# A change to a kernel

A Trainium2 kernel in raw Bass. Each change is traced through the code before it is run; then its result is given, and at the end why.

## The inputs

From the reference program:

~~~python
D_MODEL = 1024
BATCH = 1
SEQ = 1024
DEPTH = 1
EPS = 1e-6
RWKV_HEADS = 8
RWKV_HEAD_DIM = 64
D_RWKV = RWKV_HEADS * RWKV_HEAD_DIM
DECAY_LORA = 64
AAA_LORA = 64
GATE_LORA = 128
LN_X_EPS = 64e-5
MLA_HEADS = 8
QK_NOPE_DIM = 64
QK_ROPE_DIM = 32
QK_HEAD_DIM = QK_NOPE_DIM + QK_ROPE_DIM
V_HEAD_DIM = 64
D_MLA = MLA_HEADS * V_HEAD_DIM
Q_LORA = 256
KV_LORA = 128
ROPE_THETA = 10000.0
Q_BLOCK = 128
RWKV_COLS = 3 * D_RWKV + DECAY_LORA + AAA_LORA + GATE_LORA
MLA_COLS = Q_LORA + KV_LORA + QK_ROPE_DIM
N_BRANCHES = 2
D_IN = RWKV_COLS + MLA_COLS + N_BRANCHES * D_MODEL
D_BRANCH = 512
N_GROUPS = 4
EXPERTS_PER_GROUP = 8
N_EXPERTS = N_GROUPS * EXPERTS_PER_GROUP
TOP_K = 2
D_EXPERT = 256
kernel_name = "hybrid_rwkv7_mla_hmoe_adaln_block"
~~~

The reference program's inputs, by name, type and shape:

~~~text
x: float32 [1, 1024, 1024]
c: float32 [1, 1024]
positions: int32 [1, 1024]
w_ada: float32 [1, 1024, 6144]
b_ada: float32 [1, 6144]
g_norm_mix: float32 [1, 1024]
w_in: float32 [1, 1024, 4256]
mu_shift: float32 [1, 1792]
w0: float32 [1, 512]
w_decay_up: float32 [1, 64, 512]
a0: float32 [1, 512]
w_a_up: float32 [1, 64, 512]
w_g_up: float32 [1, 128, 512]
k_k: float32 [1, 512]
k_a: float32 [1, 512]
r_k: float32 [1, 8, 64]
ln_x_w: float32 [1, 512]
ln_x_b: float32 [1, 512]
g_q_a: float32 [1, 256]
w_uq: float32 [1, 256, 768]
g_kv_a: float32 [1, 128]
w_ukv: float32 [1, 128, 1024]
q_norm: float32 [1, 96]
k_norm: float32 [1, 96]
w_branch: float32 [1, 2, 512, 1024]
w_out: float32 [1, 1024, 1024]
g_norm_ffn: float32 [1, 1024]
w_router_group: float32 [1, 1024, 4]
b_router_group: float32 [1, 4]
w_router_expert: float32 [1, 1024, 32]
b_router_expert: float32 [1, 32]
w_e_gate: float32 [1, 32, 1024, 256]
w_e_up: float32 [1, 32, 1024, 256]
w_e_down: float32 [1, 32, 256, 1024]
~~~

## The kernel

This version passes the check below. Parts that the changes do not touch are left out, as marked.

~~~python
import math
from contextlib import ExitStack, contextmanager
import numpy as np
import concourse.bass as bass
from concourse import mybir
P = 128
D = 1024
SEQ = 1024
KD = D // P
NT = SEQ // P
EPS = 1e-6
HEADS = 8
N = 64
D_RWKV = HEADS * N
CT = D_RWKV // P
# ... lines 16 to 20 left out
QKD = 96
# ... lines 22 to 27 left out
SURE = 2 * SEQ // P
CHUNK = 64
# ... lines 30 to 37 left out
AX = mybir.AxisListType
# ... lines 39 to 107 left out
    for _ in range(3):
# ... lines 109 to 120 left out
def build(nc, x, c, w_ada, b_ada, g_norm_mix, g_norm_ffn, w_decay_up, w_a_up, w_g_up, g_q_a, w_uq, g_kv_a,
# ... lines 122 to 130 left out
    y_dram = nc.dram_tensor("expert_rows", (NBLK * P, D), f32, kind="Internal").ap()
    ctx = ExitStack()
    with ctx:
        def sb(st, name, shape, dt=f32):
            return st.enter_context(nc.sbuf_tensor(name, shape, dt))
# ... lines 136 to 145 left out
        def sem(st, name):
            taken.append(st.enter_context(nc.semaphore(name)))
            return taken[-1]
        def sems(st, *names):
            return [sem(st, n) for n in names]
# ... lines 151 to 158 left out
                    def _(pool):
                        for s_ in taken:
                            pool.sem_clear(s_)
                taken.clear()
        ps = ctx.enter_context(nc.psum_tensor("ps", [P, 8, 512], f32))
# ... lines 164 to 169 left out
        YTM = sb(ctx, "YTM", [P, CT, SEQ])
# ... lines 171 to 180 left out
        def C(name):
            a, b = CONST[name]
            return cst[:, a:b]
# ... lines 184 to 240 left out
                def _(sp):
                    sp.dma_start(ccol[:], c[0].rearrange("(p k) -> p k", k=KD)).then_inc(c_in, 16)
                    for b in range(CH):
                        sp.dma_start(wbuf[:, b], w_ada_v[:, :, b * 512:(b + 1) * 512]).then_inc(w_in_s[b], 16)
                    for dst, src in ((brow, b_ada[:, 0:2 * D]), (gmix, g_norm_mix)):
                        sp.dma_start(dst[:], src.broadcast_to(list(dst.shape))).then_inc(b_in, 16)
                    sp.dma_start(cst[:], consts).then_inc(const_in, 16)
                    sp.dma_start(pc[:], pcol).then_inc(const_in, 16)
                    sp.wait_ge(const_in, 32)
                @block.scalar
                def _(act):
                    act.wait_ge(c_in, 16)
                    nc.scalar.activation(csig[:], ccol[:], ACT.Sigmoid).then_inc(c_sig, 1)
                @block.vector
                def _(dve):
                    link = Chain(dve, dch)
                    dve.wait_ge(c_sig, 1)
                    link(nc.vector.tensor_tensor(csig[:], csig[:], ccol[:], ALU.mult))
                    nc.vector.tensor_copy(crep[:], csig[:].unsqueeze(2).broadcast_to([P, KD, P])).then_inc(c_rep, 1)
                    dve.wait_ge(b_in, 32)
                    for b in range(CH):
                        dve.wait_ge(mod_mm, b + 1)
                        cols = slice(b * 512, (b + 1) * 512)
                        nc.vector.tensor_tensor(mod[:, cols], ps[:, b], brow[:, cols], ALU.add).then_inc(mod_ev, 1)
                    dve.wait_ge(mod_ev, CH)
                    nc.vector.scalar_tensor_tensor(SC_M, SC_M, 1.0, gmix[:], ALU.add, ALU.mult).then_inc(dch, 1)
                @block.tensor
                def _(pe):
                    pe.wait_ge(c_rep, 1)
                    for b in range(CH):
                        pe.wait_ge(w_in_s[b], 16)
                        for k in range(KD):
                            m = nc.tensor.matmul(ps[:, b], crep[:, k], wbuf[:, b, k],
                                                 start=(k == 0), stop=(k == KD - 1))
                        m.then_inc(mod_mm, 1)
# ... lines 276 to 283 left out
        with phase() as st:
# ... lines 285 to 304 left out
            with nc.Block() as block:
# ... lines 306 to 435 left out
                def _(pe):
# ... lines 437 to 461 left out
                    def column_tile(b):
                        for n in range(2):
                            at = slice(n * 512, (n + 1) * 512)
# ... lines 465 to 485 left out
        with phase() as st:
# ... lines 487 to 497 left out
            with nc.Block() as block:
                @block.sync
                def _(sp):
                    sp.dma_start(wup[0:64], w_decay_up[0]).then_inc(up_in, 16)
                    sp.dma_start(wup[64:128], w_a_up[0]).then_inc(up_in, 16)
                    sp.dma_start(sel[:], norm_sel).then_inc(sel_in, 16)
                    sp.wait_ge(up_in, 32)
                    sp.wait_ge(sel_in, 16)
                @block.gpsimd
                def _(pool):
                    nc.gpsimd.memset(lw_pad[:, CT * SEQ:], 0.0)
                @block.scalar
                def _(act):
# ... lines 511 to 516 left out
                    for c_ in range(CT):
                        act.wait_ge(up_mm, 2 * c_ + 1)
                        nc.scalar.activation(lw[:, c_], ps[:, 0:2].rearrange("p a n -> p (a n)"), ACT.Sigmoid,
                                             bias=PC("w0", c_)).then_inc(dec, 1)
                        act.wait_ge(up_mm, 2 * c_ + 2)
                        nc.scalar.activation(aa[:, c_], ps[:, 2:4].rearrange("p a n -> p (a n)"), ACT.Sigmoid,
                                             bias=PC("a0", c_)).then_inc(a_done, 1)
# ... lines 524 to 576 left out
        with phase() as st:
# ... lines 578 to 593 left out
            S = sb(st, "S", [P, 2, CT, N])
# ... lines 595 to 620 left out
            with nc.Block() as block:
                @block.gpsimd
                def _(pool):
# ... lines 624 to 632 left out
                    for j in range(NT):
# ... lines 634 to 643 left out
                        for ch in range(2):
                            end = ex[:, 0, :, (ch + 1) * CHUNK - 1:(ch + 1) * CHUNK]
# ... lines 646 to 670 left out
                def _(act):
                    def exponentials():
                        nc.scalar.activation(ex[:, 2:4], ex[:, 2:4], ACT.Exp, scale=DECAY).then_inc(sm["ex"], 1)
                        nc.scalar.activation(ex[:, 0], cum[:], ACT.Exp, scale=DECAY).then_inc(sm["ex"], 1)
                        nc.scalar.activation(ex[:, 1], cum[:], ACT.Exp, scale=-DECAY).then_inc(sm["ex"], 1)
                    act.wait_ge(sm["pre"], 2)
                    exponentials()
                    for j in range(NT):
# ... lines 679 to 681 left out
                        nc.scalar.activation(tok[:].rearrange("p a c n -> p (a c n)"),
                                             ps[:, 1:4].rearrange("p a n -> p (a n)"), ACT.Copy).then_inc(sm["tok"], 1)
# ... lines 684 to 704 left out
                        for c_ in range(2):
# ... lines 706 to 708 left out
                            nc.scalar.activation(S[:, 1 - c_].rearrange("p c n -> p (c n)"), ps[:, 6 + c_, 0:CT * N],
                                                 ACT.Copy).then_inc(sm["st_ev"], 1)
                @block.vector
                def _(dve):
# ... lines 713 to 722 left out
                    def exponents(before):
                        nc.vector.tensor_tensor(ex[:, 2], cum[:], before, ALU.subtract).then_inc(sm["pre"], 1)
                        end = chunks(cum[:])[:, :, CHUNK - 1:CHUNK]
# ... lines 726 to 730 left out
                    for j in range(NT):
# ... lines 732 to 750 left out
                        for g in range(2):
                            for hp in range(2):
                                wait("pair", 2 * g + hp + 1)
# ... lines 754 to 787 left out
                def _(pe):
                    pe.wait_ge(init, 1 + CT)
                    pe.sem_inc(over, 1)
                    for j in range(NT):
# ... lines 792 to 795 left out
                                m = nc.tensor.transpose(ps[:, bank, c_ * P:(c_ + 1) * P], src[:, c_], C("ident"))
# ... lines 797 to 810 left out
                        for c_ in range(CT):
# ... lines 812 to 814 left out
                            for i, src in enumerate((bd, kd)):
                                for hp in range(2):
                                    half = slice(64 * hp, 64 * hp + 64)
                                    for rows in CHROWS:
                                        at = (c_ % 2) * 4 * CHUNK + i * 2 * CHUNK
# ... lines 820 to 823 left out
                                    if c_ % 2 and i:
                                        m.then_inc(sm["pair"], 1)
# ... lines 826 to 876 left out
                        for h in range(HEADS):
                            c_, half = head(h)
                            at = slice(c_ * N, (c_ + 1) * N)
# ... lines 880 to 885 left out
                        for c_ in range(CT):
                            at = slice(c_ * N, (c_ + 1) * N)
                            for ch, rows in enumerate(CHROWS):
                                for h in (2 * c_, 2 * c_ + 1):
                                    half = head(h)[1]
                                    nc.tensor.matmul(ps[half, 4 + ch, at], wu[rows, h, 0], tok_rows(0, h)[rows],
                                                     start=True, stop=True)
                            for ch, rows in enumerate(CHROWS):
                                for h in (2 * c_, 2 * c_ + 1):
                                    half = head(h)[1]
                                    nc.tensor.matmul(ps[half, 6 + ch, at], tok_rows(0, h)[rows], wu[rows, h, 1],
                                                     start=(c_ == 0), stop=False, skip_group_check=True)
                            for ch, rows in enumerate(CHROWS):
                                for h in (2 * c_, 2 * c_ + 1):
                                    half = head(h)[1]
# ... lines 901 to 903 left out
                        for c_ in range(CT):
                            for ch, rows in enumerate(CHROWS):
                                for h in (2 * c_, 2 * c_ + 1):
                                    half = head(h)[1]
# ... lines 908 to 912 left out
                        for ch in range(2):
                            if ch == 1:
                                wait("st_ev", 1)
                            for h in range(HEADS):
                                c_, half = head(h)
# ... lines 918 to 924 left out
                            for h in range(HEADS):
                                c_, half = head(h)
# ... lines 927 to 935 left out
        with phase() as st:
# ... lines 937 to 946 left out
            wg_in, cent, sq_s, var_s, root, yn, tr, gm, aff, fin, y_out, dch = sems(
# ... lines 948 to 950 left out
            with nc.Block() as block:
                @block.sync
                def _(sp):
                    sp.dma_start(wg[:], w_g_up[0]).then_inc(wg_in, 16)
                    rows2.load_bias(sp)
                    rows4.load_bias(sp)
                    for j in range(2):
                        sp.dma_start(gffn[QUARTERS[j]], g_norm_ffn[:, j * 512:(j + 1) * 512].broadcast_to([32, 512]))\
                          .then_inc(rows4.b_in, 16)
                    rows2.load(sp)
                    rows4.load(sp)
                    sp.wait_ge(fin, 2 * NT)
                    sp.dma_start(yr_dram, yT[:].rearrange("p c s -> p (c s)")).then_inc(y_out, 16)
                    rows2.store(sp, 1)
                    rows4.store(sp, 2)
                    sp.wait_ge(y_out, 16)
                @block.vector
                def _(dve):
                    link = Chain(dve, dch)
                    for t in range(NT):
# ... lines 971 to 976 left out
                        if t:
                            dve.wait_ge(sq_s, t)
                            nc.vector.tensor_reduce(var[:, (t - 1) * HEADS:t * HEADS], by_head(sq[:, (t - 1) % 2]),
                                                    AX.X, ALU.add).then_inc(var_s, 1)
                    dve.wait_ge(sq_s, NT)
                    nc.vector.tensor_reduce(var[:, (NT - 1) * HEADS:], by_head(sq[:, (NT - 1) % 2]),
                                            AX.X, ALU.add).then_inc(var_s, 1)
                    dve.wait_ge(var_s, NT)
                    nc.vector.tensor_scalar(var[:], var[:], 1.0 / N, LN_EPS, ALU.mult, ALU.add).then_inc(var_s, 1)
# ... lines 986 to 1006 left out
                    dve.wait_ge(rows4.done, 1)
                    nc.vector.scalar_tensor_tensor(rows4.row[0:64], rows4.row[0:64], 1.0, gffn[:], ALU.add, ALU.mult)\
                      .then_inc(rows4.done, 1)
                @block.gpsimd
                def _(pool):
                    rows2.replicate(nc.gpsimd)
                    rows4.replicate(nc.gpsimd)
                @block.scalar
                def _(act):
# ... lines 1016 to 1022 left out
                    for t in range(NT):
# ... lines 1024 to 1026 left out
                        for c_ in range(CT):
                            nc.scalar.activation(part[:, t % 2, c_], ps[:, t % 2, c_ * P:(c_ + 1) * P], ACT.Identity,
                                                 scale=PC("ln_w", c_), bias=PC("ln_b", c_)).then_inc(aff, 1)
                @block.tensor
                def _(pe):
# ... lines 1032 to 1034 left out
                    for t in range(NT):
# ... lines 1036 to 1039 left out
                        for c_ in range(CT):
                            m = nc.tensor.transpose(ps[:, t % 2, c_ * P:(c_ + 1) * P], yc[:, t, c_ * P:(c_ + 1) * P],
                                                    C("ident"))
# ... lines 1043 to 1059 left out
        QK, QB = 2 * HEADS, 3
        with ExitStack() as st5:
            qkT = sb(st5, "qkT", [P, QK, SEQ])
            vv = sb(st5, "vv", [P, NT, HEADS, N])
            with phase() as st:
                zm = sb(st, "zm5", [P, NT, MLA_COLS])
                wuq = sb(st, "wuq", [P, 2, HEADS * QKD])
                wukv = sb(st, "wukv", [P, HEADS * P])
                g_lat = sb(st, "g_lat", [P, Q_LORA + KV_LORA])
                g_row = sb(st, "g_row", [P, 2, QKD])
                gain = sb(st, "gain", [P, QK, QKD])
# ... lines 1071 to 1079 left out
                qk = sb(st, "qk", [P, QB, QK, QKD])
                sqk = sb(st, "sqk", [P, QK, QKD])
# ... lines 1082 to 1084 left out
                z_in, z_out, m_in, w_in5, lat, root, dch, ang_s, trig_s, zn_s, trl, trl_ev, up, q_ev, v_ev, k_ev, pe_ev, sq_s, \
                    ssn_s, nroot, nrm, gained, roped, trq, trq_a, trq_d, gain_s = sems(
                        st, "z_in", "z_out", "m_in", "w_in5", "lat", "root5", "dch5", "ang_s", "trig_s", "zn_s", "trl", "trl_ev", "up5",
                        "q_ev", "v_ev", "k_ev", "pe_ev", "sq_s5", "ssn_s", "nroot", "nrm", "gained", "roped", "trq",
                        "trq_a", "trq_d", "gain_s")
                with nc.Block() as block:
                    @block.sync
                    def _(sp):
                        sp.dma_start(zm[:].rearrange("p t n -> p (t n)"), zm_dram).then_inc(m_in, 16)
                        sp.dma_start(posi[:], pos).then_inc(m_in, 16)
                        sp.dma_start(g_row[:].rearrange("p a n -> p (a n)"),
                                     qk_gain.broadcast_to([P, 2 * QKD])).then_inc(m_in, 16)
                        sp.dma_start(g_lat[:, 0:Q_LORA], g_q_a.broadcast_to([P, Q_LORA])).then_inc(m_in, 16)
                        sp.dma_start(g_lat[:, Q_LORA:], g_kv_a.broadcast_to([P, KV_LORA])).then_inc(m_in, 16)
                        sp.dma_start(wuq[:], w_uq[0].rearrange("(k p) n -> p k n", p=P)).then_inc(w_in5, 16)
                        sp.dma_start(wukv[:], w_ukv[0]).then_inc(w_in5, 16)
                        sp.wait_ge(z_in, 1)
                        free = y_dram[SURE * P:].rearrange("(a b p) d -> a p b d", p=P, b=8)
                        for a_ in range(free.shape[0]):
                            sp.dma_start(free[a_], zrow[:].unsqueeze(1).broadcast_to([P, 8, D])).then_inc(z_out, 16)
                        sp.wait_ge(z_out, 16 * free.shape[0])
                    @block.gpsimd
                    def _(pool):
# ... lines 1108 to 1116 stand in the diff
                                pool.wait_ge(trq, 4 * (t - QB + 1))
                            nc.gpsimd.tensor_copy(
                                qk[:, t % QB, HEADS:, N:QKD],
                                zm[:, t, Q_LORA + KV_LORA:].unsqueeze(1).broadcast_to([P, HEADS, ROPE])).then_inc(pe_ev, 1)
                        rope_keys(0)
                        for t in range(NT):
                            if t + 1 < NT:
                                rope_keys(t + 1)
                            pool.wait_ge(nrm, t + 1)
                            nc.gpsimd.tensor_tensor(qk[:, t % QB], qk[:, t % QB], gain[:], ALU.mult)\
                              .then_inc(gained, 1)
                    @block.scalar
                    def _(act):
                        act.wait_ge(m_in, 80)
                        n = 0
                        for t in range(NT):
                            for i, (a, b) in enumerate(((0, Q_LORA), (Q_LORA, Q_LORA + KV_LORA))):
# ... lines 1134 to 1136 left out
                                nc.scalar.activation(junk[:, 0:b - a], zm[:, t, a:b], ACT.Square,
                                                     accum_out=sl[:, i, t:t + 1]).then_inc(lat, 1)
# ... lines 1139 to 1143 left out
                        def latents_out(t):
                            act.wait_ge(trl, t + 1)
                            nc.scalar.activation(znT[:, t % 2].rearrange("p a n -> p (a n)"), ps[:, t % 2, 0:3 * P],
                                                 ACT.Copy).then_inc(trl_ev, 1)
                        def queries_out(t):
# ... lines 1149 to 1151 left out
                            nc.scalar.activation(qk[:, t % QB, 0:HEADS].rearrange("p (a h) n -> p a (h n)", a=2),
                                                 ps[:, 2:4, 0:4 * QKD], ACT.Copy).then_inc(q_ev, 1)
# ... lines 1154 to 1159 left out
                        def values_out(t):
                            kv = ps[:, 4:6].rearrange("p a n -> p (a n)").rearrange("p (h n) -> p h n", n=P)
                            nc.scalar.activation(vv[:, t], kv[:, :, N:P], ACT.Copy).then_inc(v_ev, 1)
# ... lines 1163 to 1170 left out
                        for t in range(NT):
# ... lines 1172 to 1177 left out
                            for g in (0, 2):
                                act.wait_ge(trq, 4 * t + g + 1)
                                nc.scalar.activation(qkT[0:QKD, 4 * g:4 * g + 4, t * P:(t + 1) * P],
                                                     ps[0:QKD, 6 + g % 2].rearrange("p (h n) -> p h n", h=4), ACT.Copy)\
                                   .then_inc(trq_a, 1)
                    @block.vector
                    def _(dve):
# ... lines 1185 to 1189 left out
                        link(nc.vector.tensor_tensor(ang[:], posf[:].unsqueeze(2).broadcast_to([P, NT, 16]),
# ... lines 1191 to 1217 left out
                        def keys_out(t):
# ... lines 1219 to 1222 left out
                            nc.vector.tensor_copy(qk[:, t % QB, HEADS:, 0:N], kv[:, :, 0:N]).then_inc(k_ev, 1)
                        def mean_squares(t):
                            dve.wait_ge(sq_s, t + 1)
                            nc.vector.tensor_reduce(ssn[:, t], sqk[:], AX.X, ALU.add).then_inc(ssn_s, 1)
# ... lines 1227 to 1238 left out
                        for t in range(NT):
                            b = t % QB
                            dve.wait_ge(nroot, t + 1)
                            link(nc.vector.reciprocal(ssn[:, t], ssn[:, t]))
                            nc.vector.tensor_tensor(qk[:, b], qk[:, b],
                                                    ssn[:, t].unsqueeze(2).broadcast_to([P, QK, QKD]), ALU.mult)\
# ... lines 1245 to 1256 left out
                            for i in range(2):
                                tri = trig[:, i, t].unsqueeze(1).broadcast_to([P, QK, 16])
                                for j in range(2):
                                    link(nc.vector.tensor_tensor(rot[:, i, j], qk[:, b, :, N + 16 * j:N + 16 * j + 16],
                                                                 tri, ALU.mult))
                            nc.vector.tensor_tensor(qk[:, b, :, N:N + 16], rot[:, 1, 0], rot[:, 0, 1],
                                                    ALU.subtract).then_inc(roped, 1)
                            nc.vector.tensor_tensor(qk[:, b, :, N + 16:QKD], rot[:, 1, 1], rot[:, 0, 0],
# ... lines 1265 to 1270 left out
                    def _(pe):
                        pe.wait_ge(w_in5, 32)
                        def latent_transposes(t):
# ... lines 1274 to 1276 left out
                            for i in range(3):
                                m = nc.tensor.transpose(ps[:, t % 2, i * P:(i + 1) * P],
                                                        zn[:, t % 2, i * P:(i + 1) * P], C("ident"))
                            m.then_inc(trl, 1)
                        def up_projections(t):
# ... lines 1282 to 1286 left out
                            for i in range(2):
                                for k in range(2):
                                    nc.tensor.matmul(ps[:, 2 + i, 0:4 * QKD], znT[:, t % 2, k],
                                                     wuq[:, k, i * 4 * QKD:(i + 1) * 4 * QKD],
# ... lines 1291 to 1295 left out
                        for t in range(2):
                            latent_transposes(t)
                            up_projections(t)
                        for t in range(NT):
                            if t + 2 < NT:
                                latent_transposes(t + 2)
                                up_projections(t + 2)
                            pe.wait_ge(roped, 2 * t + 2)
                            for g in range(4):
                                done = trq_d if g % 2 else trq_a
                                if 2 * t + g // 2:
                                    pe.wait_ge(done, 2 * t + g // 2)
                                for i in range(4):
                                    m = nc.tensor.transpose(ps[0:QKD, 6 + g % 2, i * P:(i + 1) * P],
                                                            qk[:, t % QB, 4 * g + i], C("ident"))
# ... lines 1311 to 1327 stand in the diff
                        gate_weights(sp, 0, 0)
                        for j in range(KD // PIECE):
                            rows = slice(PIECE * j, PIECE * (j + 1))
                            sp.dma_start(hraw[:, 1, rows], h_pieces[:, rows]).then_inc(h_in7[j], 16)
# ... lines 1332 to 1441 stand in the diff
        with phase() as st:
            M = alias("M", [P, 2, KD, SEQ])
            G = sb(st, "G", [P, 2, KD, SEQ])
            hs = alias("hs", [P, 2, KD, SEQ])
            sb(st, "hraw_place", [P, 2, KD, SEQ])
            wh = alias("wh7", [P, 2, 1024])
            gt = sb(st, "gt7", [P, 2, 1024])[:, 0]
            wl = alias("wl7", [P, 2, 1024])
            sb(st, "wraw7_place", [P, 2, 1024])
            hh, hl = hs[:, 0], hs[:, 1]
            yl, yh = yr[:, 0:CT], yr[:, CT:2 * CT]
            ml, mh = M[:, 0], M[:, 1]
            vh = hs[:, 0, 0:CT]
            wo_l = hs[:, 1]
            def wo_h(k):
                return hs[:, 0, (k + CT) % KD]
            y_in, wo_in, gt_in, x_in7, w_hi, w_lo, h_hi, h_lo, y_hi, y_lo, v_hi, v_lo, g_mm, g_ev, b_mm, mer, m_add, \
                m_hi, m_lo, wo_hi, wo_lo, o_mm, o_ev, o_add = sems(
# ... lines 1460 to 1466 left out
            with nc.Block() as block:
                @block.sync
                def _(sp):
# ... lines 1470 to 1487 left out
                    sp.dma_start(gt, mod_dram[:, 2 * D:3 * D].broadcast_to([P, D])).then_inc(gt_in, 16)
                @block.tensor
                def _(pe):
                    def gate_tile(i, br, first):
                        pe.wait_ge(w_lo, 2 * i + (br + 1))
                        if not first:
                            pe.wait_ge(g_ev, 2 * i + (br - 1))
                        for k in range(KD):
                            if first and br == 0 and k % PIECE == 0:
                                pe.wait_ge(h_lo, k // PIECE + 1)
                            cols = slice(k * P, (k + 1) * P)
                            for n in range(2):
                                at = slice(n * 512, (n + 1) * 512)
                                m = three(ps[:, 4 * br + n], (wh[:, br, cols], wl[:, br, cols]),
                                          (hh[:, k, at], hl[:, k, at]), k, KD)
# ... lines 1503 to 1508 left out
                    def branch_tile(i, b, first):
                        pe.wait_ge(w_lo, 2 * i + (b + 1 + N_GATES))
                        for br, mov in enumerate(((yh, yl), (vh, v_lo7))):
                            if first:
# ... lines 1513 to 1517 left out
                            for n in range(2):
                                at = slice(n * 512, (n + 1) * 512)
# ... lines 1520 to 1530 left out
                    for t in range(NT):
                        if t >= 4:
                            pe.wait_ge(o_ev, t - 3)
                        rows = slice(t * P, (t + 1) * P)
                        for k in range(KD):
# ... lines 1536 to 1538 left out
                            for n in range(2):
                                at = slice(n * 512, (n + 1) * 512)
# ... lines 1541 to 1544 left out
                def _(act):
# ... lines 1546 to 1565 left out
                    for br in range(2):
                        gate(KD - 1, br)
                        if br:
                            high_part(vh, YTM[:]).then_inc(v_hi, 1)
# ... lines 1570 to 1589 left out
                def _(dve):
# ... lines 1591 to 1607 left out
                    low_part(v_lo7[:], YTM[:], vh).then_inc(v_lo, 1)
# ... lines 1609 to 1640 left out
                    for t in range(NT):
# ... lines 1642 to 1645 left out
                        nc.vector.tensor_tensor(tmp, flat(ps[:, 2 * (t % 4):2 * (t % 4) + 2]),
                                                gt, ALU.mult).then_inc(o_ev, 1)
                        dve.wait_ge(o_ev, t + 1)
                        nc.vector.tensor_tensor(x1[:, t], x1[:, t], tmp, ALU.add).then_inc(o_add, 1)
        with phase() as st:
# ... lines 1651 to 1666 left out
            both = sb(st, "both", [P, NT, NE])
# ... lines 1668 to 1674 left out
            mods, ssq, msq, root, h2_s, h2_mid, tr, tr_ev, lmm, lg_s, dch, ge, gx, mm8, z_s, plc, tb_s, x1_out = sems(
# ... lines 1676 to 1679 left out
            with nc.Block() as block:
                @block.sync
                def _(sp):
                    sp.dma_start(scf[:], mod_dram[:, 4 * D:5 * D].broadcast_to([P, D])).then_inc(mods, 16)
                    sp.dma_start(shf[:], mod_dram[:, 3 * D:4 * D].broadcast_to([P, D])).then_inc(mods, 16)
                    sp.dma_start(wr[:], w_router).then_inc(mods, 16)
                    sp.dma_start(br_[:], b_router.broadcast_to([P, NG + NE])).then_inc(mods, 16)
                    sp.dma_start(tok_i[:], tokens).then_inc(mods, 16)
                    sp.dma_start(x1_dram, x1[:].rearrange("p t d -> p (t d)")).then_inc(x1_out, 16)
                    for t in range(NT):
                        sp.wait_ge(h2_s, t + 1)
                        sp.dma_start(h2_v[t], h2[:, t % 3]).then_inc(h2_out[t % 3], 16)
                    sp.wait_ge(x1_out, 16)
                    for b in range(3):
                        sp.wait_ge(h2_out[b], 16 * len(range(b, NT, 3)))
                @block.gpsimd
                def _(pool):
                    nc.gpsimd.memset(zero_i[:], 0).then_inc(z_s, 1)
                    pool.wait_ge(z_s, 1)
                    pool.dma_start(slot_dram.rearrange("(p b) a -> p (b a)", p=P), zero_i[:]).then_inc(scattered, 16)
                    pool.wait_ge(scattered, 16)
                    pool.wait_ge(mods, 80)
                    pool.wait_ge(plc, 2)
                    for i in range(2):
                        for t in range(NT):
                            pool.indirect_dma_start(
                                out=slot_dram, in_=tok_i[:, t:t + 1], in_offset=None,
                                out_offset=bass.IndirectOffsetOnAxis(ap=place[:, i, t:t + 1].bitcast(u32), axis=0),
                            ).then_inc(scattered, 16)
                    pool.wait_ge(scattered, 16 + 2 * NT * 16)
                @block.scalar
                def _(act):
                    for t in range(NT):
                        if t:
                            act.wait_ge(ssq, t)
                        nc.scalar.activation(junk[:], x1[:, t], ACT.Square, accum_out=ss[:, t:t + 1]).then_inc(ssq, 1)
                    act.wait_ge(msq, 1)
                    nc.scalar.activation(ss[:], ss[:], ACT.Sqrt).then_inc(root, 1)
                    for t in range(NT):
                        for g in range(2):
# ... lines 1720 to 1722 left out
                            nc.scalar.activation(h2T[:, t % 2, 4 * g:4 * g + 4].rearrange("p a b -> p (a b)"),
                                                 ps[:, 2 * (t % 2) + g], ACT.Copy).then_inc(tr_ev, 1)
                    act.wait_ge(ge, 1)
                    nc.scalar.activation(g1[:], g1[:], ACT.Exp).then_inc(gx, 1)
                    act.wait_ge(ge, 2)
                    nc.scalar.activation(m1[:, 2], m1[:, 2], ACT.Exp).then_inc(gx, 1)
                @block.vector
                def _(dve):
# ... lines 1731 to 1754 left out
                    def wide(ap, n):
# ... lines 1756 to 1764 left out
                    V.tensor_tensor(g1[:], G, wide(gsum[:], NG), ALU.subtract).then_inc(ge, 1)
# ... lines 1766 to 1815 left out
                def _(pe):
# ... lines 1817 to 1839 left out
                    nc.tensor.matmul(ps[:, 6, 0:NT * NE], C("before"), sel, start=True, stop=True)
                    nc.tensor.matmul(ps[:, 7, 0:NT * NE], C("ones"), sel, start=True, stop=True).then_inc(mm8, 1)
        xst.close()
        with phase() as st:
# ... lines 1844 to 1853 left out
            gt_in, xt_s, xt_ev, gmm, sg_s, hid_mid, hid_s, ht, ht_ev, dmm, y_ev, stored, listed = sems(
# ... lines 1855 to 1864 left out
            with nc.Block() as block:
                @block.sync
                def _(sp):
                    sp.dma_start(gt[:], mod_dram[:, 5 * D:6 * D].broadcast_to([P, D])).then_inc(gt_in, 16)
                    n = steps(sp)
                    with sp.Fori(0, n) as i:
                        for b in range(B):
                            e = sp.value_load(table[0:1, bass.ds(B * i + b, 1)], min_val=0, max_val=NE - 1)
                            one = lambda v: v[bass.ds(e, 1)].rearrange("a p k n -> (a p) k n")
                            m = B * i + b
                            sp.wait_ge(gmm, m + (1 - B + FREE))
                            sp.dma_start(gu[:, b, 0], one(wg_v)).then_inc(gu_in[b], 16)
                            sp.dma_start(gu[:, b, 1], one(wu_v)).then_inc(gu_in[b], 16)
                            sp.wait_ge(dmm, 2 * m + (2 - 2 * B + FREE))
                            sp.dma_start(dn[:, b], one(wd_v)).then_inc(dn_in[b], 16)
# ... lines 1880 to 1907 left out
                                last = nc.tensor.transpose(ps[:, g, j * P:(j + 1) * P], rows[:, 4 * g + j], C("ident"))
# ... lines 1909 to 1915 left out
                            last = nc.tensor.transpose(ps[:, 4, k * P:(k + 1) * P], hrows[:, k], C("ident"))
# ... lines 1917 to 2037 left out
                def _(pool):
                    for t in range(NT):
                        for i in range(2):
                            pool.indirect_dma_start(
                                out=rows[:, 2 * t + i], out_offset=None, in_=y_dram,
                                in_offset=bass.IndirectOffsetOnAxis(ap=place[:, i, t:t + 1].bitcast(u32), axis=0))\
                                .then_inc(r_in[2 * t + i], 16)
                @block.vector
                def _(dve):
                    for t in range(NT):
                        dve.wait_ge(x1_in[t], 16)
                        for i in range(2):
                            dve.wait_ge(r_in[2 * t + i], 16)
                            if i:
                                dve.wait_ge(acc, 2 * t + 1)
                            nc.vector.scalar_tensor_tensor(x1[:, t], rows[:, 2 * t + i], top[:, i, t:t + 1], x1[:, t],
                                                           ALU.mult, ALU.add).then_inc(acc, 1)
                @block.sync
                def _(sp):
                    for t in range(NT):
                        sp.dma_start(x1[:, t], x1_v[:, t]).then_inc(x1_in[t], 16)
                    for t in range(NT):
                        sp.wait_ge(acc, 2 * t + 2)
                        sp.dma_start(out_v[t], x1[:, t]).then_inc(o_out, 16)
                    sp.wait_ge(o_out, 16 * NT)
# ... lines 2063 to 2074 left out
~~~

## The check

Each version is built for the chip and then run in the instruction-level simulator with its race detector on. The run must end, and the outputs must be finite and agree with the reference within bounds. A version can fail by a data race, a semaphore race, a deadlock, NaN or inf, wrong values, a read of memory that it has not written, or a refusal by the build. The simulator fills memory that was never written with NaN and refuses most reads of bytes that still belong to an earlier tile.

## Change 1, to the kernel above

~~~diff
--- before.py
+++ after.py
@@ -1108,9 +1108,9 @@
                         nc.gpsimd.memset(zrow[:], 0.0).then_inc(z_in, 1)
                         pool.wait_ge(m_in, 80)
                         for i in range(2):
-                            nc.gpsimd.tensor_copy(gain[:, i * HEADS:(i + 1) * HEADS],
-                                                  g_row[:, i].unsqueeze(1).broadcast_to([P, HEADS, QKD]))\
-                              .then_inc(gain_s, 1)
+                            nc.gpsimd.tensor_scalar(gain[:, i * HEADS:(i + 1) * HEADS],
+                                                    g_row[:, i].unsqueeze(1).broadcast_to([P, HEADS, QKD]),
+                                                    1.0 if i else QKD ** -0.5, None, ALU.mult).then_inc(gain_s, 1)
                         pool.wait_ge(gain_s, 2)
                         def rope_keys(t):
                             if t >= QB:
@@ -1311,17 +1311,37 @@
                                 m.then_inc(trq, 1)
             with phase() as st:
                 prob = sb(st, "prob", [P, 2, SEQ])
-                pT = sb(st, "pT", [P, 2, NT, P])
-                orow = sb(st, "orow", [P, NT, D_RWKV])
+                pT = sb(st, "pT", [P, 4, NT, P])
+                ob = sb(st, "ob", [P, 2, 2 * P])
+                rbc = sb(st, "rbc", [P, 2, 2, N])
+                identr = sb(st, "identr", [P, P], f32r)
+                causalr = sb(st, "causalr", [P, P], f32r)
                 nmax = sb(st, "nmax", [P, HEADS * NT])
                 rsum = sb(st, "rsum", [P, HEADS * NT])
-                s_mm, mx, nm, e_s, rec, tp, tp_d, tp_a, av, o_ev, tf, tf_ev = sems(
-                    st, "s_mm", "mx", "nm", "e_s", "rec", "tp", "tp_d", "tp_a", "av", "o_ev", "tf", "tf_ev")
-                items = [(h, i) for h in range(HEADS) for i in range(NT)]
-                wide = [n for n, (h, i) in enumerate(items) if i >= 4]
-                SCALE = QKD ** -0.5
-                def wides(n):
-                    return sum(w < n for w in wide)
+                masks, s_mm, nm, e_s, rec, rb, tp_lo, tp_hi, tp_d, tp_a, av, o_ev, o_mul = sems(
+                    st, "masks", "s_mm", "nm", "e_s", "rec", "rb", "tp_lo", "tp_hi", "tp_d", "tp_a", "av", "o_ev", "o_mul")
+                units = []
+                for p in range(HEADS // 2):
+                    two = (2 * p, 2 * p + 1)
+                    for qs in ((7,), (6, 0), (5, 1), (4, 2)):
+                        for h in two:
+                            units.append([(h, i, 0 if i == qs[0] else qs[0] + 1) for i in qs])
+                    units.append([(h, 3, 4 * (h % 2)) for h in two])
+                NU = len(units)
+                first = [sum(len(v) for v in units[:u]) for u in range(NU + 1)]
+                pairs, where = [], {}
+                for u, blocks in enumerate(units):
+                    for j, (h, i, o) in enumerate(blocks):
+                        where[h, i] = (u, o, first[u] + j)
+                        if h % 2:
+                            pairs.append((h // 2, i))
+                ends = [[m for m, (p, i) in enumerate(pairs) if where[2 * p + 1, i][0] == u] for u in range(NU)]
+                index = {pair: m for m, pair in enumerate(pairs)}
+                def users(u):
+                    return max(index[h // 2, i] for h, i, o in units[u])
+                def score(u, i, o):
+                    bank = 2 * (u % 2)
+                    return ps[:, bank:bank + 2].rearrange("p a n -> p (a n)")[:, o * P:(o + i + 1) * P]
                 with nc.Block() as block:
                     @block.sync
                     def _(sp):
@@ -1332,110 +1352,134 @@
                         gate_weights(sp, 0, 1)
                     @block.tensor
                     def _(pe):
-                        def scores(n):
-                            h, i = items[n]
-                            if n >= 2:
-                                pe.wait_ge(e_s, n - 1)
-                            bank = 2 * (n % 2)
-                            q = qkT[0:QKD, h, i * P:(i + 1) * P]
-                            kT_ = qkT[0:QKD, HEADS + h]
-                            for a in range(0, i * P, 512):
-                                w_ = min(512, i * P - a)
-                                nc.tensor.matmul(ps[:, bank + a // 512, 0:w_], q, kT_[:, a:a + w_], start=True, stop=True)
-                            at = (i % 4) * P
-                            o = ps[:, bank + i // 4, at:at + P]
-                            nc.tensor.matmul(o, q, kT_[:, i * P:(i + 1) * P], start=True, stop=False)
-                            nc.tensor.matmul(o, C("ident"), C("causal"), start=False, stop=True).then_inc(s_mm, 1)
-                        def turn(n):
-                            h, i = items[n]
-                            pe.wait_ge(e_s, n + 1)
-                            if n:
-                                pe.wait_ge(tp_d, n)
-                            if wides(n):
-                                pe.wait_ge(tp_a, wides(n))
+                        def scores(u):
+                            if u >= 2:
+                                pe.wait_ge(e_s, first[u - 1])
+                            for h, i, o in units[u]:
+                                q = qkT[0:QKD, h, i * P:(i + 1) * P]
+                                kT_ = qkT[0:QKD, HEADS + h]
+                                at, end = o * P, (o + i) * P
+                                while at < end:
+                                    to = min(end, (at // 512 + 1) * 512)
+                                    nc.tensor.matmul(ps[:, 2 * (u % 2) + at // 512, at % 512:at % 512 + to - at], q,
+                                                     kT_[:, at - o * P:to - o * P], start=True, stop=True)
+                                    at = to
+                                diag = ps[:, 2 * (u % 2) + end // 512, end % 512:end % 512 + P]
+                                nc.tensor.matmul(diag, q, kT_[:, i * P:(i + 1) * P], start=True, stop=False)
+                                nc.tensor.matmul(diag, identr[:], causalr[:], start=False, stop=True).then_inc(s_mm, 1)
+                        def turn(u):
+                            pe.wait_ge(e_s, first[u + 1])
+                            for half, (done, free) in enumerate(((tp_lo, tp_d), (tp_hi, tp_a))):
+                                if u:
+                                    pe.wait_ge(free, u)
+                                for k in range(4):
+                                    at = (4 * half + k) * P
+                                    m = nc.tensor.transpose(ps[:, 4 + half, k * P:(k + 1) * P],
+                                                            prob[:, u % 2, at:at + P], C("ident"))
+                                m.then_inc(done, 1)
+                        def values(m):
+                            p, i = pairs[m]
+                            bank = 6 + m % 2
+                            pe.wait_ge(rb, m + 1)
+                            if m >= 2:
+                                pe.wait_ge(o_ev, m - 1)
+                            nc.tensor.matmul(ps[:, bank, P:2 * P], rbc[:, m % 2].rearrange("p a n -> p (a n)"), C("ident"),
+                                             start=True, stop=True)
+                            pe.wait_ge(tp_d, where[2 * p + 1, i][0] + 1)
+                            pe.wait_ge(tp_a, where[2 * p + 1, i][0] + 1)
                             for k in range(i + 1):
-                                m = nc.tensor.transpose(ps[:, 4 + k // 4, (k % 4) * P:(k % 4 + 1) * P],
-                                                        prob[:, n % 2, k * P:(k + 1) * P], C("ident"))
-                            m.then_inc(tp, 1)
-                        def values(n):
-                            h, i = items[n]
-                            pe.wait_ge(tp_d, n + 1)
-                            if wides(n + 1):
-                                pe.wait_ge(tp_a, wides(n + 1))
-                            if n >= 2:
-                                pe.wait_ge(o_ev, n - 1)
-                            for k in range(i + 1):
-                                m = nc.tensor.matmul(ps[:, 6 + n % 2, 0:N], pT[:, n % 2, k], vv[:, k, h],
-                                                     start=(k == 0), stop=(k == i))
-                            m.then_inc(av, 1)
+                                for hp in range(2):
+                                    u, o, _ = where[2 * p + hp, i]
+                                    j = nc.tensor.matmul(ps[64 * hp:64 * hp + 64, bank, 0:P], vv[:, k, 2 * p + hp],
+                                                         pT[:, u % 4, o + k], start=(k == 0), stop=(k == i))
+                            j.then_inc(av, 1)
+                        pe.wait_ge(masks, 2)
                         scores(0)
-                        for n in range(len(items)):
-                            if n + 1 < len(items):
-                                scores(n + 1)
-                            turn(n)
-                            if n:
-                                values(n - 1)
-                        values(len(items) - 1)
-                        pe.wait_ge(o_ev, len(items))
-                        for t in range(NT):
-                            if t >= 2:
-                                pe.wait_ge(tf_ev, t - 1)
-                            for c_ in range(CT):
-                                m = nc.tensor.transpose(ps[:, t % 2, c_ * P:(c_ + 1) * P],
-                                                        orow[:, t, c_ * P:(c_ + 1) * P], C("ident"))
-                            m.then_inc(tf, 1)
+                        for u in range(NU):
+                            if u + 1 < NU:
+                                scores(u + 1)
+                            turn(u)
+                            if u:
+                                for m in ends[u - 1]:
+                                    values(m)
+                        for m in ends[NU - 1]:
+                            values(m)
+                    @block.gpsimd
+                    def _(pool):
+                        def scaled(m):
+                            p, i = pairs[m]
+                            pool.wait_ge(o_ev, m + 1)
+                            nc.gpsimd.tensor_tensor(YTM[:, p, i * P:(i + 1) * P], ob[:, m % 2, 0:P], ob[:, m % 2, P:],
+                                                    ALU.mult).then_inc(o_mul, 1)
+                        for m in range(len(pairs)):
+                            pool.wait_ge(rec, m + 1)
+                            if m >= 2:
+                                pool.wait_ge(av, m - 1)
+                            nc.gpsimd.tensor_copy(rbc[:, m % 2],
+                                                  rsum[:, 2 * m:2 * m + 2].unsqueeze(2).broadcast_to([P, 2, N]))\
+                              .then_inc(rb, 1)
+                            if m >= 2:
+                                scaled(m - 2)
+                        scaled(len(pairs) - 2)
+                        scaled(len(pairs) - 1)
                     @block.scalar
                     def _(act):
-                        for n, (h, i) in enumerate(items):
-                            act.wait_ge(nm, n + 1)
-                            if n >= 2:
-                                act.wait_ge(tp, n - 1)
-                            bank = 2 * (n % 2)
-                            s_ = ps[:, bank:bank + 2].rearrange("p a n -> p (a n)")[:, 0:(i + 1) * P]
-                            nc.scalar.activation(prob[:, n % 2, 0:(i + 1) * P], s_, ACT.Exp, bias=nmax[:, n:n + 1],
-                                                 scale=SCALE, accum_out=rsum[:, n:n + 1]).then_inc(e_s, 1)
-                            if i >= 4:
-                                act.wait_ge(tp, n + 1)
-                                if n >= 2:
-                                    act.wait_ge(av, n - 1)
-                                nc.scalar.activation(pT[:, n % 2, 4:i + 1].rearrange("p k n -> p (k n)"),
-                                                     ps[:, 5, 0:(i - 3) * P], ACT.Copy).then_inc(tp_a, 1)
+                        def exponentials(u):
+                            if u >= 2:
+                                act.wait_ge(tp_hi, u - 1)
+                            for h, i, o in units[u]:
+                                n = where[h, i][2]
+                                at = 2 * index[h // 2, i] + h % 2
+                                act.wait_ge(nm, n + 1)
+                                nc.scalar.activation(prob[:, u % 2, o * P:(o + i + 1) * P], score(u, i, o), ACT.Exp,
+                                                     bias=nmax[:, n:n + 1], accum_out=rsum[:, at:at + 1]).then_inc(e_s, 1)
+                        nc.scalar.activation(identr[:], C("ident"), ACT.Copy).then_inc(masks, 1)
+                        nc.scalar.activation(causalr[:], C("causal"), ACT.Copy).then_inc(masks, 1)
+                        exponentials(0)
+                        for u in range(NU):
+                            act.wait_ge(tp_hi, u + 1)
+                            if u >= 4:
+                                act.wait_ge(av, users(u - 4) + 1)
+                            nc.scalar.activation(pT[:, u % 4, 4:].rearrange("p k n -> p (k n)"), ps[:, 5], ACT.Copy)\
+                               .then_inc(tp_a, 1)
+                            if u + 1 < NU:
+                                exponentials(u + 1)
                     @block.vector
                     def _(dve):
-                        def peak(n):
-                            h, i = items[n]
-                            dve.wait_ge(s_mm, n + 1)
-                            bank = 2 * (n % 2)
-                            s_ = ps[:, bank:bank + 2].rearrange("p a n -> p (a n)")[:, 0:(i + 1) * P]
-                            nc.vector.tensor_reduce(nmax[:, n:n + 1], s_, AX.X, ALU.max).then_inc(mx, 1)
-                            dve.wait_ge(mx, n + 1)
-                            nc.vector.tensor_scalar(nmax[:, n:n + 1], nmax[:, n:n + 1], -SCALE, None, ALU.mult)\
-                              .then_inc(nm, 1)
-                        def out_rows(n):
-                            h, i = items[n]
-                            dve.wait_ge(rec, n + 1)
-                            dve.wait_ge(av, n + 1)
-                            nc.vector.tensor_scalar(orow[:, i, h * N:(h + 1) * N], ps[:, 6 + n % 2, 0:N],
-                                                    rsum[:, n:n + 1], None, ALU.mult).then_inc(o_ev, 1)
-                        peak(0)
-                        for n, (h, i) in enumerate(items):
-                            if n + 1 < len(items):
-                                peak(n + 1)
-                            dve.wait_ge(e_s, n + 1)
-                            nc.vector.reciprocal(rsum[:, n:n + 1], rsum[:, n:n + 1]).then_inc(rec, 1)
-                            dve.wait_ge(tp, n + 1)
-                            if n >= 2:
-                                dve.wait_ge(av, n - 1)
-                            k = min(4, i + 1)
-                            nc.vector.tensor_copy(pT[:, n % 2, 0:k].rearrange("p k n -> p (k n)"), ps[:, 4, 0:k * P])\
+                        def peaks(u):
+                            for h, i, o in units[u]:
+                                n = where[h, i][2]
+                                dve.wait_ge(s_mm, n + 1)
+                                nc.vector.tensor_reduce(nmax[:, n:n + 1], score(u, i, o), AX.X, ALU.max, negate=True)\
+                                  .then_inc(nm, 1)
+                        def turned(u):
+                            dve.wait_ge(tp_lo, u + 1)
+                            if u >= 4:
+                                dve.wait_ge(av, users(u - 4) + 1)
+                            nc.vector.tensor_copy(pT[:, u % 4, 0:4].rearrange("p k n -> p (k n)"), ps[:, 4])\
                               .then_inc(tp_d, 1)
-                            if n:
-                                out_rows(n - 1)
-                        out_rows(len(items) - 1)
-                        for t in range(NT):
-                            dve.wait_ge(tf, t + 1)
-                            nc.vector.tensor_copy(YTM[:, :, t * P:(t + 1) * P],
-                                                  ps[:, t % 2].rearrange("p (c n) -> p c n", c=CT)).then_inc(tf_ev, 1)
+                        def reciprocals(m):
+                            p, i = pairs[m]
+                            dve.wait_ge(e_s, where[2 * p + 1, i][2] + 1)
+                            nc.vector.reciprocal(rsum[:, 2 * m:2 * m + 2], rsum[:, 2 * m:2 * m + 2]).then_inc(rec, 1)
+                        def out_rows(m):
+                            dve.wait_ge(av, m + 1)
+                            if m >= 2:
+                                dve.wait_ge(o_mul, m - 1)
+                            nc.vector.tensor_copy(ob[:, m % 2], ps[:, 6 + m % 2, 0:2 * P]).then_inc(o_ev, 1)
+                        peaks(0)
+                        for u in range(NU):
+                            if u + 1 < NU:
+                                peaks(u + 1)
+                            turned(u)
+                            for m in ends[u]:
+                                reciprocals(m)
+                            if u >= 2:
+                                for m in ends[u - 2]:
+                                    out_rows(m)
+                        for u in (NU - 2, NU - 1):
+                            for m in ends[u]:
+                                out_rows(m)
         xst = ctx.enter_context(ExitStack())
         yr = alias("yr7", [P, NT, D])
         x1 = sb(xst, "x1", [P, NT, D])
~~~

### Trace

1. Hunks in order.
- Hunk 1: `gain` is built by Pool `tensor_scalar`; query heads get `QKD ** -0.5`, key heads 1.0. `gain_s` is unchanged.
- Hunk 2: `pT` grows to 4 slots. New are `ob`, `rbc`, `identr`, `causalr` (f32r) and `masks, rb, tp_lo, tp_hi, o_mul`. `orow, mx, tp, tf, tf_ev` go. The tables `units, first, pairs, where, ends` are added.
- Hunk 3: PE `scores` (banks 0-3), `turn` (4, 5), `values` (6, 7); a new Pool block; ACT exponentials and the copy of bank 5; DVE `peaks`, `turned`, `reciprocals`, `out_rows`. `YTM` is now written by Pool.

2. Tables. Each p gives 9 units; NU = 36, 64 items, 32 pairs.
- For p=0: u0 (0,7,0); u1 (1,7,0); u2 (0,6,0),(0,0,7); u3 the same for h=1; u4 (0,5,0),(0,1,6); u5; u6 (0,4,0),(0,2,5); u7; u8 (0,3,0),(1,3,4).
- Every unit fills 8 blocks, so `prob[:, u % 2]` is fully written before `turn` reads it.
- first = 0,1,2,4,6,8,10,12,14,16.
- ends: u1 [0], u3 [1,2], u5 [3,4], u7 [5,6], u8 [7], u10 [8], u12 [9,10]; even heads' units are empty.
- users: u0,u1 → 0; u2,u3 → 2; u4,u5 → 4; u6,u7 → 6; u8 → 7.

3. Values. The scale on the query gain multiplies all 96 columns before the linear rotation, so scores arrive scaled, and Exp uses scale 1 with the negated maximum. `values` gives `vv.T @ pT`, [64 dims, 128 queries], on partitions `64*hp`. `rbc.T @ ident` puts head a's reciprocal for query q on partition a*64+n, column q. The product fits `YTM[:, p, i*P:(i+1)*P]`. `rsum` column `2*index + h%2` matches `rsum[:, 2m:2m+2]`.

4. Written-bits. The Trainium skill, "PSUM — Partial Sum Buffer", states that a starting matmul clears bits, not data, over its bank and the quadrants it writes. Does a start cut into an open group? In `scores` the diagonal pair is adjacent, with nothing between. In `values` the broadcast matmul closes first, and hp=0 and hp=1 own quadrants 0-1 and 2-3. Columns P:2P keep their data. All these use full-row weights, so no row-tile pair arises. The sums are sound. The definition of `f32r` is left out of the printed lines.

5. Does the schedule deadlock? PE order: scores0, scores1, turn0, scores2, turn1, scores3, turn2, values0, scores4, turn3, scores5, turn4, values1, values2.
- values0 needs rb≥1: reciprocals(0), DVE iteration 1, after turned(1), which needs turn1. Available.
- values2 needs rb≥3 (Pool waits rec≥3, av≥1) and o_ev≥1: out_rows(0), DVE iteration 3, after peaks(4), turned(3). Available.
- Pool scaled(0) follows rb=3; out_rows(2), DVE iteration 5, waits o_mul≥1, met. turned(4) waits av≥1; turned(6) waits av≥3, both issued earlier on PE.
- values4 (PE iteration 6) needs rb≥5: Pool first runs scaled(1), needing o_ev≥2, DVE iteration 5. That iteration needs scores6 and turn5, both earlier. o_ev≥3 arrives there too.
- values5, 6 (iteration 8) need o_ev≥5 from DVE iteration 7, which needs scores8, turn7. values7 (iteration 9) needs o_ev≥6 from out_rows(5), DVE iteration 9, after peaks(10), turned(9) (tp_lo≥10, av≥5). turn9 and scores10 precede values7. out_rows(5) waits o_mul≥4, scaled(3), after rb=6. rb≥8 needs scaled(4), o_ev≥5, and av≥6: met.
- out_rows(7), iteration 10, needs o_mul≥6, scaled(5), after rb=8: met. out_rows(8), iteration 12, needs scaled(6), after rbc(8), rec≥9 from iteration 10: met.
- End: ends[34]=[29,30], ends[35]=[31]. values31 needs o_ev≥30, out_rows(29), needing scaled(27), after rbc(29), av≥28: met. out_rows(31) needs scaled(29), after rbc(31), av≥30. No cycle forms.

6. SBUF reuse.
- `prob`: `act.wait_ge(tp_hi, u - 1)` covers both halves of turn(u-2), since the Trainium skill, "TensorE: Matmul & The Clock Gate", states that matmuls complete in program order.
- `pT`: both writers wait `av ≥ users(u-4)+1`. values(m) waits tp_d, tp_a up to the odd head's unit, the later one.
- `rbc`: `pool.wait_ge(av, m - 1)`. `ob`: `dve.wait_ge(o_mul, m - 1)` and `pool.wait_ge(o_ev, m + 1)`.
- `identr`, `causalr`: `pe.wait_ge(masks, 2)`.
- `rsum`: the wait on e_s for the odd head's item covers the even one, which is earlier in the count.
Each reuse has its line.

7. PSUM banks 4-7. turn(u) waits tp_d≥u before bank 4 and tp_a≥u before bank 5; readers wait tp_lo, tp_hi. values(m) waits o_ev≥m-1 before its bank; out_rows waits av≥m+1. These banks are ordered.

8. Score banks against PE reuse. scores(u) waits `e_s ≥ first[u-1]`, every exponential of unit u-2; each of those waited nm for its own peak. Reuse across units is closed.

9. Score banks inside one unit. Do the two items of a unit share a bank while different engines touch it? Take u=2, banks 0-1.
- Item n=2 (0,6,0) occupies columns 0-895: bank 0 and bank 1 columns 0-383. Its last matmul raises s_mm to 3.
- Item n=3 (0,0,7): end=896, `diag` is bank 1 columns 384-511. PE issues these two matmuls right away; the only wait in `scores` is at its top.
- DVE `peaks(2)`: `dve.wait_ge(s_mm, n + 1)` = 3, then `tensor_reduce` reads `score(2, 6, 0)`, bank 1 included, all 128 partitions.
- Nothing holds that read until s_mm=4, and nothing holds PE's writes until nm=3. A PE write and a DVE read meet in bank 1, same quadrants, unordered.
- The Trainium skill, "PSUM — Partial Sum Buffer", states that two engines in one bank and quadrant collide even on disjoint columns, reads against reads included.
- Second instance: ACT's Exp of n=2 waits only nm≥3, reading bank 1, while DVE's peak of n=3 (waits s_mm≥4) reads bank 1 columns 384-511. Also unordered.
- The same holds for u=3 (bank 3), u=4 (items end at column 768), u=6 (640), in every p. Only the (7,) units and u8, split at column 512, escape.
- The old code kept one item per bank pair, so its per-item waits were bank-wide; here they are not.

10. Space. `pT` gains 8 KiB, the small tiles add under 5 KiB, and `orow`'s 16 KiB goes; the phase shrinks.

11. Weighing. Counts, values and SBUF reuse close, and no deadlock appears. The missing order in step 9 exists on every schedule, first at unit 2 in bank 1, early in the attention phase. The bytes are disjoint, so it surfaces only as a bank conflict, not as an address overlap; whether the detector tracks banks is something the Trainium skill does not say, though the check lists bank conflicts among races. A refusal over the f32r operands is possible but not shown by the printed lines. The forecast is a data race by PSUM bank conflict.

Verdict before the run: it fails with a data race (chance of passing: 27 in 100).

### Result

The version failed with a data race.

~~~text
PsumBankConflict: PSUM bank conflict (core 0): DVE READ(ps) and the earlier PE WRITE(ps) both use PSUM bank 1, partitions 0-31, and nothing orders them: the earlier instruction is PE instruction #4974 and engine DVE is only synchronized with PE instructions through #4972.
Prior Instruction I-7832 :  PE Matmult out=[dt.float32@ps_set+896:[[4096, 128], [1, 128]]] in=[dt.float32r@causalr_set:[[128, 128], [1, 128]], dt.float32r@identr_set:[[128, 128], [1, 128]]] start_tensor_calc=False stop_tensor_calc=True tile_size=(128, 128) tile_position=(0, 0)  update:S[s_mm]++1
Current Instruction I-9330 : DVE TensorReduce wait:S[s_mm]>=3 out=[dt.float32@nmax_set+2:[[64, 128], [1, 1]]] in=[dt.float32@ps_set:[[4096, 128], [1, 896]]] op=AluOpType.max axis=AxisListType.X negate=True  update:S[nm]++1
~~~

## Trying a fix

Step 9 found this fault: DVE's 896-column peak waits `s_mm` >= 3, while PE #4974 writes `ps` offset 896 in bank 1. Both waits must cover the unit: `s_mm` separates PE from DVE, and `nm` separates DVE from ACT, its second instance.

~~~diff
--- before.py
+++ after.py
@@ -1431,5 +1431,5 @@
                                 n = where[h, i][2]
                                 at = 2 * index[h // 2, i] + h % 2
-                                act.wait_ge(nm, n + 1)
+                                act.wait_ge(nm, first[u + 1])
                                 nc.scalar.activation(prob[:, u % 2, o * P:(o + i + 1) * P], score(u, i, o), ACT.Exp,
                                                      bias=nmax[:, n:n + 1], accum_out=rsum[:, at:at + 1]).then_inc(e_s, 1)
@@ -1450,5 +1450,5 @@
                             for h, i, o in units[u]:
                                 n = where[h, i][2]
-                                dve.wait_ge(s_mm, n + 1)
+                                dve.wait_ge(s_mm, first[u + 1])
                                 nc.vector.tensor_reduce(nmax[:, n:n + 1], score(u, i, o), AX.X, ALU.max, negate=True)\
                                   .then_inc(nm, 1)
~~~

With `first[u + 1]`, all score matmuls of a unit precede its peaks, and all its peaks precede its exponentials. The existing `e_s` wait protects reuse two units later. Neither stronger wait needs work from a later unit, so no deadlock should arise, and space is unchanged. The remaining risk is a fault hidden until now, such as the interleaved halves in `values` or numerical bounds; that weighs less than the closed ordering. Chance of passing: 77 in 100.

The patched version passed the check.

The run shows no further fault and confirms that the schedule completes with both waits; the patched version was not run on a chip, and neither wait was tested alone. The patch cures the fault: each wait adds real order. It gives up the overlap of scores, peaks and exponentials inside a unit. "Both waits must cover the unit" is too wide: u8's two items meet at column 512 and share no bank.

## Why change 1 failed

The deciding rule is on the Trainium skill's page "PSUM — Partial Sum Buffer": two engines in one bank and quadrant collide even on disjoint columns, reads against reads included. Before the change, per-item waits were enough because each item owned its bank pair. On a chip, harm comes when the accesses overlap: that page reports `PSUM_COLLISION`, status 1004 and mostly wrong data for the reader.

The trace in hindsight. Step 9 decided it, and its first instance is the one the run reported. Its second, the Exp of n=2 against the peak of n=3, was not reported on its own; the patched version changes the `nm` wait as well, and no version with only the DVE wait changed is shown. Two clauses are false against the printed text, and neither changes the forecast. Step 11 says the check lists bank conflicts among races, but the check names only a data race and a semaphore race. Step 4 calls all the weights full-row, but `q = qkT[0:QKD, ...]` has 96 rows; it starts at partition 0 like the others. The result settles step 11's doubts: the detector tracks banks, and the build accepted the f32r operands, whose definition step 4 noted as left out. The patched version supports steps 3 and 5 in the simulator, for slightly stronger waits; it settles nothing about the chip.

To carry over. When a change packs several independently signalled results into shared PSUM banks, list the banks each result's columns touch. Check that any two accesses by different engines to one bank and quadrant are ordered, one way or the other, even where their columns are disjoint.
